# A change to a kernel

A Trainium2 kernel in Tile for eight cores. Each change is traced through the code before it is run; then its result is given, and at the end why.

## The inputs

From the reference program:

~~~python
D_MODEL = 2048
BATCH = 1
SEQ = 512
DEPTH = 1
D_MIX = D_MODEL
D_CONV = D_MIX // 2
CONV_WIDTH = 3
N_HEADS = 8
HEAD_DIM = 128
D_ATTN = N_HEADS * HEAD_DIM
N_KV_HEADS = 2
GQA_GROUP = N_HEADS // N_KV_HEADS
D_KV = N_KV_HEADS * HEAD_DIM
N_BRANCH = 3
CMP_LEN = 32
CMP_STRIDE = 16
CMP_HIDDEN = 256
SLC_LEN = 64
N_SLC = 16
WINDOW = 512
Q_BLOCK = 128
ROPE_THETA = 10000.0
D_FF = 4 * D_MODEL
EPS = 1e-6
FORCE_BONUS = 1e4
D_IN = 3 * D_CONV + D_ATTN + 2 * N_BRANCH * D_KV + N_BRANCH * N_HEADS
kernel_name = "hybrid_shortconv_nsa_adaln_block"
_drawn_inputs = setup_float32
def setup_float32(seed: int = 0) -> dict:
    key = jax.random.key(0)
    ks = jax.random.split(key, 24)
    f32 = jnp.float32
    def nrm(k, shape, s):
        return jax.random.normal(k, shape, f32) * s
    L = DEPTH
    return {
        "x": nrm(ks[0], (BATCH, SEQ, D_MODEL), 1.0),
        "c": nrm(ks[1], (BATCH, D_MODEL), 1.0),
        "w_ada": nrm(ks[2], (L, D_MODEL, 6 * D_MODEL), 0.5 * D_MODEL ** -0.5),
        "b_ada": nrm(ks[3], (L, 6 * D_MODEL), 0.02),
        "norm1_g": 1.0 + nrm(ks[4], (L, D_MODEL), 0.02),
        "w_in": nrm(ks[5], (L, D_MODEL, D_IN), D_MODEL ** -0.5),
        "conv_w": nrm(ks[6], (L, CONV_WIDTH, D_CONV), CONV_WIDTH ** -0.5),
        "conv_b": nrm(ks[7], (L, D_CONV), 0.02),
        "cmp_pe_k": nrm(ks[8], (L, CMP_LEN, HEAD_DIM), 0.1),
        "cmp_pe_v": nrm(ks[9], (L, CMP_LEN, HEAD_DIM), 0.1),
        "cmp_w1_k": nrm(ks[10], (L, CMP_LEN * HEAD_DIM, CMP_HIDDEN), (CMP_LEN * HEAD_DIM) ** -0.5),
        "cmp_w2_k": nrm(ks[11], (L, CMP_HIDDEN, HEAD_DIM), CMP_HIDDEN ** -0.5),
        "cmp_w1_v": nrm(ks[12], (L, CMP_LEN * HEAD_DIM, CMP_HIDDEN), (CMP_LEN * HEAD_DIM) ** -0.5),
        "cmp_w2_v": nrm(ks[13], (L, CMP_HIDDEN, HEAD_DIM), CMP_HIDDEN ** -0.5),
        "gnorm_conv_g": 1.0 + nrm(ks[14], (L, D_CONV), 0.02),
        "gnorm_attn_g": 1.0 + nrm(ks[15], (L, D_ATTN), 0.02),
        "w_out": nrm(ks[16], (L, D_MIX, D_MODEL), D_MIX ** -0.5),
        "norm2_g": 1.0 + nrm(ks[17], (L, D_MODEL), 0.02),
        "w_ff1": nrm(ks[18], (L, D_MODEL, D_FF), D_MODEL ** -0.5),
        "w_ff2": nrm(ks[19], (L, D_FF, D_MODEL), D_FF ** -0.5),
        "normf_g": 1.0 + nrm(ks[20], (D_MODEL,), 0.02),
    }
def setup_float32(seed=0):
    import zlib
    import numpy as np
    out = dict(_drawn_inputs(seed))
    spreads = {}
    factors = {'norm1_g': 7.133,
     'conv_b': 191.53,
     'cmp_pe_k': 8.0,
     'cmp_pe_v': 13.234,
     'gnorm_conv_g': 112.316,
     'gnorm_attn_g': 109.901,
     'norm2_g': 18.091,
     'normf_g': 24.011}
    for name, (base, spread) in spreads.items():
        noise = np.random.default_rng([zlib.crc32(name.encode()), seed]).standard_normal(out[name].shape)
        drawn = base * np.exp(spread * noise) if base else spread * noise
        out[name] = __import__('jax').numpy.asarray(drawn.astype(out[name].dtype))
    for name, factor in factors.items():
        out[name] = (out[name] * factor).astype(out[name].dtype)
    return out
def setup_inputs():
    return {k: jnp.asarray(v).astype(jnp.bfloat16) for k, v in setup_float32(0).items()}
~~~

## The kernel

This version passes the check below. Parts that the changes do not touch are left out, as marked.

~~~python
import numpy as np
import ml_dtypes
import concourse.bass as bass
from concourse import mybir
BF = mybir.dt.bfloat16
F32 = mybir.dt.float32
FP = mybir.dt.float16
ALU = mybir.AluOpType
ACT = mybir.ActivationFunctionType
AX = mybir.AxisListType
EPS = 1e-6
ALL = [list(range(8))]
EIGHT = ("core_a", "core_b", "hbm")
def input_shard_spec():
    return {
        "norm1_g": (None, EIGHT),
        "norm2_g": (None, EIGHT),
        "conv_w": (None, None, EIGHT),
        "conv_b": (None, EIGHT),
        "gnorm_conv_g": (None, EIGHT),
        "gnorm_attn_g": (None, EIGHT),
        "normf_g": (EIGHT,),
# ... lines 23 to 30 left out
def _tables():
# ... lines 32 to 41 left out
    for c in range(4):
        for n in range(31):
            cb[:, c, n] = np.where(16 * n + 31 <= c * 128 + p, 0.0, -1e9)
    tab = np.concatenate([cos, sin, rot, np.eye(128)], axis=1).astype(np.float16)
    msk = np.concatenate([causal, cb.reshape(128, 512), np.eye(128)], axis=1)
    return tab, msk.astype(ml_dtypes.bfloat16)
def kernel(tc, ins, outs):
    nc = tc.nc
    V, S, G, P, SP = nc.vector, nc.scalar, nc.gpsimd, nc.tensor, nc.sync
    out = outs[0]
    ET = mybir.EngineType
    tab_np, msk_np = _tables()
    d_tab = nc.inline_tensor(tab_np, name="tabs")
    d_msk = nc.inline_tensor(msk_np, name="masks")
    cc_np = np.zeros((8, 128, 2), np.float32)
    for r in range(8):
        e = 1.0 if [0, 0, 1, 1, 2, 3, 4, 5][r] % 2 == 0 else 0.0
        cc_np[r, :, 0] = e
        cc_np[r, :, 1] = 1.0 - e
    d_cc = nc.inline_tensor(cc_np, name="corec")
    pidA = S.partition_id()
    pidV = V.partition_id()
    chain = []
    def wload(o, i, depth=3):
        ins_ = SP.dma_start(out=o, in_=i)
        if len(chain) >= depth:
            tc.add_manual_dep(
                ins_.ins,
                chain[-depth].ins.name,
                mybir.DependencyInfo(mybir.DependencyClass.Sync, mybir.DependencyReason.DATA),
                reason="dma depth",
            )
        chain.append(ins_)
        return ins_
    pending = []
    def fill(ns):
        t = 0
        while pending and t < ns:
            try:
                t += next(pending[0])
            except StopIteration:
                pending.pop(0)
    def drain(gen):
        if gen in pending:
            while pending[0] is not gen:
                fill(1)
            while pending and pending[0] is gen:
                fill(1)
    with (
        tc.sbuf_pool(name="keep", bufs=1) as K,
        tc.psum_pool(name="ps", bufs=1) as PS,
        tc.manual_schedule(engines={ET.PE, ET.DVE, ET.Activation, ET.Pool}),
    ):
        def ps(tag, shape, dt=F32):
            n = {"mm": 2, "s": 3, "t": 2, "o": 1}[tag]
            return PS.tile(shape, dt, tag=tag, bufs=n, name="ps_" + tag)
        ident = K.tile([128, 128], BF, name="ident")
        idf = K.tile([128, 128], F32, name="idf")
        cc = K.tile([128, 2], F32, name="cc")
        mhalf = K.tile([128, 4], F32, name="mhalf")
        ones = K.tile([128, 1], BF, name="ones")
        wff1 = K.tile([128, 16, 1024], BF, name="wff1")
        vec = K.tile([128, 40], F32, name="vec")
        xo = K.tile([128, 4, 256], BF, name="xo")
        g12 = K.tile([128, 2, 256], BF, name="g12")
        nfB = K.tile([128, 256], F32, name="nfB")
        m2 = K.tile([128, 4], F32, name="m2")
        x1 = K.tile([128, 4, 256], F32, name="x1")
        e1 = K.tile([128, 8, 4], F32, name="e1")
        hb = K.tile([128, 4 * 8 * 259], BF, name="hb")
        hT = hb[:, 0:8192].bitcast(FP).rearrange("p (k t) -> p k t", k=16)
        h2T = hb[:].rearrange("p (c r f) -> p c r f", c=4, r=8)
        h2p = [K.tile([128, 259], BF, name=f"h2p{c}") for c in range(4)]
        x1b = [K.tile([128, 256], BF, name=f"x1b{c}") for c in range(4)]
        jk2 = K.tile([128, 256], BF, name="jk2")
        V.memset(mhalf[:], -0.5)
        V.memset(ones[:], 1.0)
        def rsq(o, ss, scale, tmp):
            V.tensor_scalar(out=tmp, in0=ss, scalar1=scale, scalar2=EPS, op0=ALU.mult, op1=ALU.add)
            G.tensor_tensor(out=o, in0=tmp, in1=mhalf[:, 0 : o.shape[-1]], op=ALU.pow)
        with tc.sbuf_pool(name="early", bufs=1) as E, tc.sbuf_pool(name="wk", bufs=2) as W:
            tab = E.tile([128, 1280], FP, name="tab")
            msk = E.tile([128, 640], BF, name="msk")
            cosT, sinT = tab[:, 0:512], tab[:, 512:1024]
            rotM, identF = tab[:, 1024:1152], tab[:, 1152:1280]
            causal = msk[:, 0:128]
            cmpb = msk[:, 128:640].rearrange("p (c n) -> p c n", c=4)
            ycA = E.tile([128, 8, 516], BF, name="ycA")
            yaA = [E.tile([128, 8, 129], BF, name=f"yaA{c}") for c in range(4)]
            wgA = E.tile([128, 8, 48], BF, name="wgA")
            kvA = E.tile([128, 8, 512], FP, name="kvA")
            hidA = E.tile([128, 8, 62], F32, name="hidA")
            ctx1 = tc.collective(
                replica_groups=ALL,
                shared_outs=[e1[:], wgA[:], kvA[:], hidA[:], ycA[:]]
                + [t[:] for t in yaA] + [hb[:]],
                sems=13,
            )
            cc1 = ctx1.__enter__()
            sem = list(cc1.sems)
            def ag(o, i, pat="R p f -> S p R f", a2a=False):
                s = sem.pop(0)
                kw = dict(rearrange=pat) if a2a else dict(repeat=pat)
                inc = cc1.remote_dma_broadcast_einops(o, i, remote_sem=s, **kw)
                cc1.wait_inc(s, inc, acquire=[o])
            crow = E.tile([16, 128], BF, name="crow")
            rows1 = E.tile([14, 128], BF, name="rows1")
            rows2 = E.tile([26, 128], BF, name="rows2")
            ada1 = E.tile([128, 16, 2, 256], BF, tag="b16", bufs=2, name="ada")
            x = E.tile([128, 4, 2048], BF, tag="b16", bufs=2, name="x")
            asrc = ins["w_ada"][0, :, :].rearrange("(k p) (j m) -> p k j m", p=128, j=6)
            S.dma_start(out=ident[:], in_=d_msk[:, 640:768])
            S.dma_start(out=crow[:], in_=ins["c"][0, :].rearrange("(k p) -> k p", p=128))
            warm = E.tile([128, 4], F32, name="warm")
            S.activation(warm[:], mhalf[:], ACT.Tanh)
            S.dma_start(out=rows1[12:14, :], in_=ins["norm1_g"][0, :].rearrange("(k p) -> k p", p=128))
            bsrc = ins["b_ada"][0, :].rearrange("(j s h m) -> h s j m", j=6, s=8, h=2)
            for h in range(2):
                S.dma_start(out=rows1[6 * h : 6 * h + 6, :], in_=bsrc[h, bass.ds(pidA, 1), :, :])
            def xload(c):
                wload(x[:, c, :], ins["x"][0, c * 128 : (c + 1) * 128, :])
            xload(0)
            pidS = SP.partition_id()
            xload(1)
            def ada_load(t, js):
                for kh in range(2):
                    for n, j in enumerate(js):
                        wload(
                            t[:, 8 * kh : 8 * kh + 8, n, :],
                            asrc[:, 8 * kh : 8 * kh + 8, j, bass.ds(pidS * 256, 256)],
                        )
            ada_load(ada1, [0, 1])
            for c in (2, 3):
                xload(c)
            wsrc = ins["w_in"][0, :, :].rearrange("(k p) n -> p k n", p=128)
            wkv = E.tile([128, 16, 256], BF, tag="w8", bufs=2, name="wkv")
            fsel = pidS // 2 + pidS // 5 + pidS // 7
            wkv_ = []
            for kh in range(2):
                wkv_ += [None]
                wkv_[kh] = wload(wkv[:, 8 * kh : 8 * kh + 8, :], wsrc[:, 8 * kh : 8 * kh + 8, bass.ds(4096 + fsel * 256, 256)])
            SP.dma_start(out=tab[:], in_=d_tab[:, :])
            SP.dma_start(out=cc[:], in_=d_cc[bass.ds(pidS, 1), :, :].rearrange("o p f -> (o p) f"))
            wgp = E.tile([128, 2, 24], BF, name="wgp")
            SP.dma_start(
                out=wgp[:],
                in_=ins["w_in"][0, bass.ds(pidS * 256, 256), 5632:5656].rearrange("(h p) n -> p h n", p=128),
            )
            wqc = [E.tile([128, 16, 128], BF, tag="wqc", bufs=4, name=f"wqc{n}") for n in range(4)]
            wload(wqc[0][:], wsrc[:, :, bass.ds(3072 + pidS * 128, 128)])
            isk = (pidS // 2) % 2 == 0
            isv = (pidS // 2) % 2 == 1
            def either(out_, k_, v_):
                a_ = SP.dma_start(out=out_, in_=k_, cond=isk)
                b_ = SP.dma_start(out=out_, in_=v_, cond=isv)
                tc.declare_no_dep(b_.ins, a_.ins, reason="only one of the two runs")
            either(rows2[8:24, :], ins["cmp_pe_k"][0, :, :], ins["cmp_pe_v"][0, :, :])
            cw1 = E.tile([128, 16, 256], BF, tag="w8", bufs=2, name="cw1")
            for kh in range(2):
                either(
                    cw1[:, 8 * kh : 8 * kh + 8, :],
                    *[
                        ins[nm][0, :, :].rearrange("(l p) n -> p l n", p=128)[:, 8 * kh : 8 * kh + 8, :]
                        for nm in ("cmp_w1_k", "cmp_w1_v")
                    ],
                )
            for n, off in ((1, 1024), (2, 2048)):
                for kh in range(2):
                    wload(
                        wqc[n][:, 8 * kh : 8 * kh + 8, :],
                        wsrc[:, 8 * kh : 8 * kh + 8, bass.ds(off + pidS * 128, 128)],
                    )
            SP.dma_start(out=msk[:], in_=d_msk[:, 0:640])
            wb_ = [
                wload(wqc[3][:, 8 * kh : 8 * kh + 8, :], wsrc[:, 8 * kh : 8 * kh + 8, bass.ds(pidS * 128, 128)])
                for kh in range(2)
            ]
            cw2 = E.tile([128, 2, 2, 128], BF, name="cw2")
            for n, nm in enumerate(("cmp_w2_k", "cmp_w2_v")):
                SP.dma_start(out=cw2[:, n, :, :], in_=ins[nm][0, :, :].rearrange("(t p) n -> p t n", p=128))
            ada2 = E.tile([128, 16, 2, 256], BF, tag="b16", bufs=2, name="ada2")
            ada_load(ada2, [2, 5])
            wout = E.tile([128, 16, 256], BF, tag="w8", bufs=2, name="wout")
            wosrc = ins["w_out"][0, :, :].rearrange("(k p) n -> p k n", p=128)
            for kh in range(2):
                wload(wout[:, 8 * kh : 8 * kh + 8, :], wosrc[:, 8 * kh : 8 * kh + 8, :])
            ada3 = E.tile([128, 16, 2, 256], BF, tag="b16", bufs=2, name="ada3")
            ada_load(ada3, [3, 4])
            f1src = ins["w_ff1"][0, :, :].rearrange("(k p) n -> p k n", p=128)
            for mp in range(4):
                for kh in range(2):
                    wload(
                        wff1[:, 8 * kh : 8 * kh + 8, 256 * mp : 256 * mp + 256],
                        f1src[:, 8 * kh : 8 * kh + 8, 256 * mp : 256 * mp + 256],
                        depth=2,
                    )
            def b_of(j):
                return vec[:, j : j + 7 : 6]
            def gemv(t, pg):
                for kt in range(16):
                    for n in range(2):
                        for h in range(2):
                            P.matmul(
                                pg[:, 2 * n + h : 2 * n + h + 1],
                                lhsT=t[:, kt, n, h * 128 : (h + 1) * 128], rhs=sc[:, kt : kt + 1],
                                start=(kt == 0 and n == 0 and h == 0), stop=(kt == 15 and n == 1 and h == 1),
                            )
                            yield 33
            def steps(g, n=1000):
                for _ in range(n):
                    if next(g, None) is None:
                        return
            rr = [W.tile([128, 1], F32, bufs=4, name="r") for _ in range(4)]
            jk = E.tile([128, 2048], BF, tag="jkz", name="jk")
            def xsq(c, na=1088):
                sa = W.tile([128, 1], F32, name="sa")
                sb = W.tile([128, 1], F32, name="sb")
                S.activation(jk[:, 0:na], x[:, c, 0:na], ACT.Square, accum_out=sa[:])
                V.scalar_tensor_tensor(
                    out=jk[:, na:2048], in0=x[:, c, na:2048], scalar=1.0, in1=x[:, c, na:2048],
                    op0=ALU.mult, op1=ALU.mult, accum_out=sb[:],
                )
                tmp = W.tile([128, 1], F32, name="tmp")
                V.tensor_scalar(out=tmp[:], in0=sb[:], scalar1=sa[:], scalar2=None, op0=ALU.add)
                rsq(rr[c][:], tmp[:], 1.0 / 2048, tmp[:])
            def xdg(c):
                dg = W.tile([128, 128], FP, name="dg")
                V.tensor_scalar(out=dg[:], in0=ident[:], scalar1=rr[c][:], scalar2=None, op0=ALU.mult)
                return dg
            def modulate(kt):
                R, h = kt // 2, kt % 2
                if kt % 4 == 3:
                    S.activation(
                        hT[:, kt, :], hT[:, kt, :], ACT.Identity, bias=e1[:, R, 2 + h : 3 + h],
                        scale=e1[:, R, h : h + 1],
                    )
                else:
                    V.tensor_scalar(
                        out=hT[:, kt, :], in0=hT[:, kt, :], scalar1=e1[:, R, h : h + 1],
                        scalar2=e1[:, R, 2 + h : 3 + h], op0=ALU.mult, op1=ALU.add,
                    )
            def xtrans(c, dg, then=None):
                for kq in range(4):
                    pt = ps("mm" if kq % 2 else "s", [128, 4, 128])
                    for k in range(4):
                        kt = 4 * kq + k
                        P.matmul(
                            pt[:, k, :], lhsT=x[:, c, kt * 128 : (kt + 1) * 128], rhs=dg[:],
                            start=True, stop=True,
                        )
                    dst = hT[:, 4 * kq : 4 * kq + 4, c * 128 : (c + 1) * 128]
                    if kq % 2 == 0:
                        S.copy(dst, pt[:])
                    else:
                        V.tensor_copy(dst, pt[:])
                    if then and kq:
                        for kt in range(4 * kq - 4, 4 * kq):
                            then(kt)
                if then:
                    for kt in range(12, 16):
                        then(kt)
            xsq(0)
            pc = ps("t", [128, 16], BF)
            P.transpose(pc[:], crow[:], ident[0:16, 0:16])
            cT = E.tile([128, 16], F32, name="cT")
            V.tensor_copy(cT[:], pc[:])
            th = E.tile([128, 16], F32, name="th")
            S.activation(th[:], cT[:], ACT.Tanh, scale=0.5)
            V.tensor_scalar(out=th[:], in0=th[:], scalar1=0.5, scalar2=0.5, op0=ALU.mult, op1=ALU.add)
            sc = E.tile([128, 16], FP, name="sc")
            V.tensor_tensor(out=sc[:], in0=th[:], in1=cT[:], op=ALU.mult)
            pv = ps("t", [128, 14], BF)
            P.transpose(pv[:], rows1[:], ident[0:14, 0:14])
            V.tensor_copy(vec[:, 0:14], pv[:])
            V.tensor_copy(idf[:], ident[:])
            xsq(1)
            pg = ps("t", [128, 4])
            e1p = E.tile([128, 4], F32, name="e1p")
            t1 = E.tile([128, 2], F32, name="t1")
            xtrans(0, xdg(0))
            ge1 = gemv(ada1, pg)
            steps(ge1, 32)
            S.dma_start(out=rows2[0:2, :], in_=ins["norm2_g"][0, :].rearrange("(k p) -> k p", p=128))
            S.dma_start(out=rows2[2:5, :], in_=ins["conv_w"][0, :, :])
            xtrans(1, xdg(1))
            steps(ge1)
            V.tensor_tensor(out=e1p[:, 2:4], in0=pg[:, 0:2], in1=b_of(0), op=ALU.add)
            V.tensor_tensor(out=t1[:], in0=pg[:, 2:4], in1=b_of(1), op=ALU.add)
            e1done = V.scalar_tensor_tensor(
                out=e1p[:, 0:2], in0=t1[:], scalar=1.0, in1=vec[:, 12:14], op0=ALU.add, op1=ALU.mult
            )
            tc.add_manual_dep(
                wkv_[0].ins, e1done.ins.name,
                mybir.DependencyInfo(mybir.DependencyClass.Sync, mybir.DependencyReason.DATA),
                reason="exchange first",
            )
            ag(e1[:], e1p[:])
            xsq(2)
            xsq(3)
            pwm = ps("o", [128, 512])
            for _ in range(7):
                P.matmul(pwm[:], lhsT=ident[:], rhs=x[:, 0, 0:512], start=True, stop=True)
            xtrans(2, xdg(2))
            xtrans(3, xdg(3), modulate)
            ag(wgA[:], wgp[:].rearrange("p h n -> p (h n)"))
            S.dma_start(out=rows2[5:6, :], in_=ins["conv_b"][:, :])
            S.dma_start(out=rows2[6:7, :], in_=ins["gnorm_conv_g"][:, :])
            S.dma_start(out=rows2[7:8, :], in_=ins["gnorm_attn_g"][:, :])
            S.dma_start(out=rows2[24:26, :], in_=ins["normf_g"][:].rearrange("(k p) -> k p", p=128))
            ckv = E.tile([128, 512], FP, tag="c1", name="ckv")
            skv = E.tile([128, 512], FP, tag="c2", name="skv")
            V.tensor_scalar(out=ckv[:], in0=cosT, scalar1=cc[:, 0:1], scalar2=cc[:, 1:2], op0=ALU.mult, op1=ALU.add)
            V.tensor_scalar(out=skv[:], in0=sinT, scalar1=cc[:, 0:1], scalar2=None, op0=ALU.mult)
            V.tensor_copy(xo[:], x[:, :, bass.ds(pidV * 256, 256)])
            def projg(w, pm):
                for kt in range(16):
                    P.matmul(pm[:], lhsT=w(kt), rhs=hT[:, kt, :], start=(kt == 0), stop=(kt == 15))
                    yield 263
            def rope1(pm, scale):
                u = W.tile([128, 512], FP, name="u")
                S.activation(u[:], pm[:], ACT.Copy, scale=scale)
                return u
            def rope2(u, co, si, dst):
                pr = ps("t", [128, 512])
                P.matmul(pr[:], lhsT=rotM, rhs=u[:], start=True, stop=True)
                a = W.tile([128, 512], FP, bufs=1, name="ra")
                b = W.tile([128, 512], FP, bufs=1, name="rb")
                V.tensor_tensor(out=a[:], in0=u[:], in1=co, op=ALU.mult)
                V.tensor_tensor(out=b[:], in0=pr[:], in1=si, op=ALU.mult)
                return V.tensor_tensor(out=dst, in0=a[:], in1=b[:], op=ALU.add)
            kvS = E.tile([128, 8, 512], FP, name="kvS")
            pm0 = ps("mm", [128, 512])
            steps(projg(lambda kt: wkv[:, kt, 0:128], pm0))
            u0 = rope1(pm0, 1.0)
            pm1 = ps("mm", [128, 512])
            g1_ = projg(lambda kt: wkv[:, kt, 128:256], pm1)
            steps(g1_, 5)
            rope2(u0, ckv[:], skv[:], kvS[:, 0, :])
            V.tensor_copy(kvS[:, 1:3, :], kvS[:, 0:1, :].to_broadcast([128, 2, 512]))
            G.tensor_copy(kvS[:, 3, :], kvS[:, 0, :])
            steps(g1_)
            u1_ = rope1(pm1, 1.0)
            pmq = ps("mm", [128, 512])
            gq = projg(lambda kt: wqc[0][:, kt, :], pmq)
            steps(gq, 2)
            rope2(u1_, ckv[:], skv[:], kvS[:, 4, :])
            V.tensor_copy(kvS[:, 5:7, :], kvS[:, 4:5, :].to_broadcast([128, 2, 512]))
            S.copy(kvS[:, 7, :], kvS[:, 4, :])
            ag(kvA[:], kvS[:], "R p S f -> S p R f", a2a=True)
            steps(gq)
            uq = rope1(pmq, 128.0 ** -0.5)
            Gt = E.tile([128, 2, 2, 128], FP, name="Gt")
            G.memset(Gt[:], 0.0)
            kvc = E.tile([128, 3, 512], FP, name="kvc")
            V.memset(kvc[:, 2, :], 0.0)
            for g in range(2):
                kvdone = V.tensor_copy(kvc[:, g, 0:496], kvS[:, 4 * g, bass.ds((pidV % 2) * 16, 496)])
            tc.add_manual_dep(
                wb_[0].ins, kvdone.ins.name,
                mybir.DependencyInfo(mybir.DependencyClass.Sync, mybir.DependencyReason.DATA),
                reason="exchange first",
            )
            pv2 = ps("t", [128, 26], BF)
            P.transpose(pv2[:], rows2[:], ident[0:26, 0:26])
            V.tensor_copy(vec[:, 14:40], pv2[:])
            V.tensor_copy(kvc[:, 2, 0:16], vec[:, 22:38])
            wg = E.tile([128, 16, 3], BF, name="wg")
            V.tensor_copy(wg[:], wgA[:].rearrange("p r (h n) -> p (r h) n", h=2)[:, :, bass.ds(pidV * 3, 3)])
            pgt = ps("t", [128, 4, 3])
            for c in range(4):
                for kt in range(16):
                    P.matmul(
                        pgt[:, c, :], lhsT=hT[:, kt, c * 128 : (c + 1) * 128], rhs=wg[:, kt, :],
                        start=(kt == 0), stop=(kt == 15),
                    )
            qT = E.tile([128, 512], FP, name="qT")
            rope2(uq, cosT, sinT, qT[:])
            gate = E.tile([128, 4, 3], F32, name="gate")
            S.activation(gate[:], pgt[:], ACT.Tanh, scale=0.5)
            V.tensor_scalar(out=gate[:], in0=gate[:], scalar1=0.5, scalar2=0.5, op0=ALU.mult, op1=ALU.add)
            vm = E.tile([128, 1], F32, name="vm")
            V.tensor_scalar(out=vm[:], in0=cmpb[:, 0, 0:1], scalar1=0.0, scalar2=None, op0=ALU.is_ge)
            V.tensor_tensor(out=gate[:, 0, 0:1], in0=gate[:, 0, 0:1], in1=vm[:], op=ALU.mult)
            hidS = E.tile([128, 8, 62], F32, name="hidS")
            phs = []
            for t in range(2):
# ... lines 428 to 435 left out
                pec = E.tile([128, 1], F32, name=f"pec{t}")
                V.tensor_copy(pec[:], ph[:, 62:63])
                for g in range(2):
                    V.tensor_scalar(
                        out=hidS[:, 4 * g : 4 * g + 4, 31 * t : 31 * t + 31],
                        in0=ph[:, 31 * g : 31 * g + 31].unsqueeze(1).to_broadcast([128, 4, 31]),
                        scalar1=pec[:], scalar2=None, op0=ALU.add,
                    )
            ag(hidA[:], hidS[:], "R p S f -> S p R f", a2a=True)
            ycp = E.tile([128, 516], BF, name="ycp")
            cv = {}
            def conv():
                pm = ps("mm", [128, 512])
                yield from projg(lambda kt: wqc[1][:, kt, :], pm)
                cv["uc"] = E.tile([128, 512], BF, tag="c1", name="ucs")
                S.copy(cv["uc"][:], pm[:])
                pm = ps("mm", [128, 512])
                yield from projg(lambda kt: wqc[2][:, kt, :], pm)
                cv["h"] = pm
                pm = ps("mm", [128, 512])
                yield from projg(lambda kt: wqc[3][:, kt, :], pm)
                cv["b"] = pm
            def conv1():
                vpad = E.tile([128, 514], BF, tag="c2", name="vpad")
                G.memset(vpad[:, 0:2], 0.0)
                V.tensor_tensor(out=vpad[:, 2:514], in0=cv["h"][:], in1=cv["uc"][:], op=ALU.mult)
                z = E.tile([128, 512], F32, tag="jkz", name="z")
                S.activation(z[:], vpad[:, 2:514], ACT.Identity, bias=vec[:, 19:20], scale=vec[:, 18:19])
                cv["z"], cv["v"] = z, vpad
            def conv2():
                z, vpad = cv["z"], cv["v"]
                for k in (1, 0):
                    V.scalar_tensor_tensor(
                        out=z[:], in0=vpad[:, k : k + 512], scalar=vec[:, 16 + k : 17 + k], in1=z[:],
                        op0=ALU.mult, op1=ALU.add,
                    )
            def conv3():
                z = cv["z"]
                V.tensor_tensor(out=z[:], in0=cv["b"][:], in1=z[:], op=ALU.mult)
                ysq = E.tile([128, 512], BF, tag="c1", name="ysq")
                S.activation(ysq[:], z[:], ACT.Square)
                V.tensor_scalar(out=ycp[:, 0:512], in0=z[:], scalar1=vec[:, 20:21], scalar2=None, op0=ALU.mult)
                conv.ysq = ysq
            def conv_end():
                pq = ps("t", [128, 4])
                for c in range(4):
                    P.matmul(
                        pq[:, c : c + 1], lhsT=conv.ysq[:, c * 128 : (c + 1) * 128], rhs=ones[:],
                        start=True, stop=True,
                    )
                V.tensor_copy(ycp[:, 512:516], pq[:])
                ag(ycA[:], ycp[:])
            def mod_g():
                cv["pg"] = ps("t", [128, 4])
                yield from gemv(ada2, cv["pg"])
            gcol = E.tile([128, 6], FP, name="gcol")
            def mod_g1():
                pg = cv["pg"]
                V.tensor_tensor(out=gcol[:, 0:2], in0=pg[:, 0:2], in1=b_of(2), op=ALU.add)
                V.tensor_tensor(out=gcol[:, 2:4], in0=pg[:, 2:4], in1=b_of(5), op=ALU.add)
                V.tensor_copy(gcol[:, 4:6], vec[:, 38:40])
            def mod_g2():
                for n in range(3):
                    pb = ps("t", [128, 256])
                    for h in range(2):
                        P.matmul(
                            pb[:, h * 128 : (h + 1) * 128],
                            lhsT=gcol[:, 2 * n + h : 2 * n + h + 1].to_broadcast([128, 128]), rhs=identF,
                            start=True, stop=True,
                        )
                    S.copy(g12[:, n, :] if n < 2 else nfB[:], pb[:])
            def fold1(kh):
                V.tensor_tensor(
                    out=wout[:, 4 * kh : 4 * kh + 4, :], in0=wout[:, 4 * kh : 4 * kh + 4, :],
                    in1=g12[:, 0:1, :].to_broadcast([128, 4, 256]), op=ALU.mult,
                )
            def mod_n2():
                pg = ps("t", [128, 4])
                yield from gemv(ada3, pg)
                V.tensor_tensor(out=m2[:, 2:4], in0=pg[:, 0:2], in1=b_of(3), op=ALU.add)
                t2 = E.tile([128, 2], F32, name="t2")
                V.tensor_tensor(out=t2[:], in0=pg[:, 2:4], in1=b_of(4), op=ALU.add)
                V.scalar_tensor_tensor(
                    out=m2[:, 0:2], in0=t2[:], scalar=1.0, in1=vec[:, 14:16], op0=ALU.add, op1=ALU.mult
                )
            g_conv, g_mg, g_n2 = conv(), mod_g(), mod_n2()
            pending += [g_conv]
            kcT = E.tile([128, 128], FP, name="kcT")
            vcm = E.tile([128, 128], FP, name="vcm")
            def gelu():
                hx = E.tile([128, 2, 62], F32, name="hx")
                ha = E.tile([128, 2, 62], F32, name="ha")
                V.tensor_tensor(out=hx[:], in0=hidA[:, 0:4:2, :], in1=hidA[:, 1:4:2, :], op=ALU.add)
                V.tensor_tensor(out=ha[:], in0=hx[:], in1=hx[:], op=ALU.mult)
                V.scalar_tensor_tensor(
                    out=ha[:], in0=ha[:], scalar=1.0 / 0.044715, in1=hx[:], op0=ALU.add, op1=ALU.mult
                )
                S.activation(ha[:], ha[:], ACT.Tanh, scale=0.7978845608028654 * 0.044715)
                return hx, ha
            def gelu2(hx, ha):
                V.scalar_tensor_tensor(
                    out=Gt[:, :, :, 0:31], in0=ha[:].rearrange("p k (t j) -> p k t j", t=2), scalar=1.0,
                    in1=hx[:].rearrange("p k (t j) -> p k t j", t=2), op0=ALU.add, op1=ALU.mult,
                )
            def cmp2():
                pk = ps("t", [128, 2, 128])
                for t in range(2):
                    P.matmul(pk[:, 0, :], lhsT=cw2[:, 0, t, :], rhs=Gt[:, 0, t, :], start=(t == 0), stop=(t == 1))
                for t in range(2):
                    P.matmul(pk[:, 1, :], lhsT=Gt[:, 1, t, :], rhs=cw2[:, 1, t, :], start=(t == 0), stop=(t == 1))
                S.activation(kcT[:], pk[:, 0, :], ACT.Copy, scale=0.5)
                S.activation(vcm[:], pk[:, 1, :], ACT.Copy, scale=0.5)
            kT = {1: kvA[:, 4, :], 2: kvA[:, 6, :]}
            vN = {}
            for b, sl in ((1, 5), (2, 7)):
                vN[b] = E.tile([128, 4, 128], FP, name=f"vN{b}")
            def vtrans():
                for b, sl in ((1, 5), (2, 7)):
                    pt = ps("t", [128, 4, 128], FP)
                    for kb in range(4):
                        P.transpose(pt[:, kb, :], kvA[:, sl, kb * 128 : (kb + 1) * 128], identF)
                    S.copy(vN[b][:], pt[:])
            st = [dict() for _ in range(4)]
            ptc = E.tile([128, 4, 128], BF, name="ptc")
            def a_s(c):
# ... lines 561 to 563 left out
                d["nm"] = W.tile([128, 2], F32, name="nm")
                d["rs"] = W.tile([128, 2], F32, name="rs")
                d["p"] = {}
                for b in (1, 2):
# ... lines 568 to 573 left out
                    pb = W.tile([128, n], BF, tag=f"pb{b}", name=f"pb{b}")
# ... lines 575 to 578 left out
            def a_d(c):
                d = st[c]
                V.reciprocal(d["rs"][:], d["rs"][:])
                V.tensor_tensor(out=d["rs"][:], in0=d["rs"][:], in1=gate[:, c, 1:3], op=ALU.mult)
                d["dg"] = {}
                for b in (1, 2):
                    dg = W.tile([128, 128], BF, tag="dgw", bufs=4, name="dgw")
                    V.tensor_scalar(
                        out=dg[:], in0=ident[:], scalar1=d["rs"][:, b - 1 : b], scalar2=None, op0=ALU.mult
                    )
                    d["dg"][b] = dg
            def a_t(c):
                d = st[c]
                d["pt"] = {}
                for b in (1, 2):
# ... lines 594 to 599 left out
                    pts = E.tile([128, (c + 1) * 128], BF, name=f"pts{c}{b}")
# ... lines 601 to 606 left out
            def x_s():
# ... lines 608 to 613 left out
                nm = E.tile([128, 4], F32, name="nmc")
                rs = E.tile([128, 4], F32, name="rsc")
                V.tensor_reduce(out=nm[:], in_=sp[:], axis=AX.X, op=ALU.max, negate=True)
                pc_ = E.tile([128, 4, 128], BF, name="pcmp")
# ... lines 618 to 622 left out
            def x_d():
                rs = cm["rs"]
                V.reciprocal(rs[:], rs[:])
                V.tensor_tensor(out=rs[:], in0=rs[:], in1=gate[:, :, 0], op=ALU.mult)
                cm["dg"] = []
                for c in range(4):
                    dg = W.tile([128, 128], BF, tag="dgc", bufs=4, name="dgc")
                    V.tensor_scalar(out=dg[:], in0=ident[:], scalar1=rs[:, c : c + 1], scalar2=None, op0=ALU.mult)
                    cm["dg"].append(dg)
            def x_t():
                pt = ps("t", [128, 4, 128])
                for c in range(4):
                    P.matmul(pt[:, c, :], lhsT=cm["p"][:, c, :], rhs=cm["dg"][c][:], start=True, stop=True)
                S.copy(ptc[:], pt[:])
            def a_o(c):
# ... lines 638 to 646 left out
                d["yap"] = W.tile([128, 129], BF, bufs=4, name="yap")
                d["sq"] = W.tile([128, 128], BF, bufs=4, name="sq")
                S.activation(d["sq"][:], po[:], ACT.Square)
                S.activation(d["yap"][:, 0:128], po[:], ACT.Copy, scale=vec[:, 21:22])
            def a_q(c):
                d = st[c]
                pq = ps("o", [128, 1])
                P.matmul(pq[:], lhsT=d["sq"][:], rhs=ones[:], start=True, stop=True)
                V.tensor_copy(d["yap"][:, 128:129], pq[:])
                ag(yaA[c][:], d["yap"][:])
# ... lines 657 to 704 left out
            rc = E.tile([128, 4], F32, name="rc")
            sc4 = E.tile([128, 4], F32, name="sc4")
            tc4 = E.tile([128, 4], F32, name="tc4")
            def r2_of(hf):
                s2 = K.tile([128, 2], F32, name=f"s2{hf}")
                r2 = K.tile([128, 2], F32, name=f"r2{hf}")
                V.tensor_reduce(
                    out=s2[:], in_=h2T[:, 2 * hf : 2 * hf + 2, :, 258], axis=AX.X, op=ALU.add
                )
                rsq(r2[:], s2[:], 1.0 / 2048, s2[:])
                return r2
            def o_c(c):
                pw = ps("mm" if c < 2 else "s", [128, 2, 256])
# ... lines 718 to 742 left out
            def o_x(c):
                d = st[c]
                V.scalar_tensor_tensor(
                    out=x1[:, c, :], in0=d["pw"][:, 1, :], scalar=ra[:, c : c + 1], in1=d["u1"],
                    op0=ALU.mult, op1=ALU.add,
                )
            def o_t(c):
                px = ps("t", [128, 2, 128], BF)
                for h in range(2):
                    P.transpose(px[:, h, :], x1b[c][:, h * 128 : (h + 1) * 128], ident[:])
                V.tensor_scalar(
                    out=h2p[c][:, 0:128], in0=px[:, 0, :], scalar1=m2[:, 0:1], scalar2=None, op0=ALU.mult,
                )
                S.activation(h2p[c][:, 129:257], px[:, 1, :], ACT.Copy, scale=m2[:, 1:2])
                ag(h2T[:, c, :, :], h2p[c][:])
            ra = E.tile([128, 4], F32, name="ra1")
            sa4 = E.tile([128, 4], F32, name="sa4")
            ta4 = E.tile([128, 4], F32, name="ta4")
# ... lines 761 to 764 left out
            def ra_of(c):
                V.tensor_reduce(
                    out=sa4[:, c : c + 1], in_=yaA[c][:, :, 128:129].rearrange("p r c -> p c r"),
                    axis=AX.X, op=ALU.add,
                )
                rsq(ra[:, c : c + 1], sa4[:, c : c + 1], 1.0 / 1024, ta4[:, c : c + 1])
# ... lines 771 to 791 left out
        with tc.sbuf_pool(name="late", bufs=1) as L, tc.sbuf_pool(name="wk2", bufs=2) as W:
            wff2 = L.tile([128, 64, 256], BF, name="wff2")
# ... lines 794 to 796 left out
            aT = [L.tile([128, 8, 8, 256], BF, name=f"aT{h}") for h in range(2)]
            fA = [L.tile([128, 8, 257], BF, name=f"fA{c}") for c in range(4)]
            r2B = L.tile([128, 4, 128], F32, name="r2B")
            shw = L.tile([128, 8], F32, name="shw")
            with tc.collective(
                replica_groups=ALL, shared_outs=[t[:] for t in aT] + [t[:] for t in fA], sems=12
            ) as cc1:
                sem = list(cc1.sems)
                def ag2(o, i, pat):
                    s = sem.pop(0)
                    inc = cc1.remote_dma_broadcast_einops(o, i, remote_sem=s, repeat=pat)
                    cc1.wait_inc(s, inc, acquire=[o])
                def r2_bc(hf, r2):
                    pr = ps("t", [128, 2, 128])
                    for c in range(2):
                        P.matmul(
                            pr[:, c, :], lhsT=r2[:, c : c + 1].to_broadcast([128, 128]), rhs=idf[:],
                            start=True, stop=True,
                        )
                    S.copy(r2B[:, 2 * hf : 2 * hf + 2, :], pr[:])
                def f1(hf, m):
                    w = 129 if hf == 0 else 128
                    pf = ps("mm", [128, 2, w])
                    for kt in range(16):
                        R, h = kt // 2, kt % 2
                        P.matmul(
                            pf[:], lhsT=wff1[:, kt, m * 128 : (m + 1) * 128],
                            rhs=h2T[:, 2 * hf : 2 * hf + 2, R, 129 * h : 129 * h + w],
                            start=(kt == 0), stop=(kt == 15),
                        )
                    return pf
                def f1e(hf, m, pf, dst):
                    if hf == 0:
                        V.tensor_copy(shw[:, m : m + 1], pf[:, 0, 128:129])
                    t = W.tile([128, 2, 128], F32, name="t")
                    V.tensor_tensor(
                        out=t[:], in0=pf[:, :, 0:128], in1=r2B[:, 2 * hf : 2 * hf + 2, :], op=ALU.mult
                    )
                    rl = W.tile([128, 256], F32, name="rl")
                    S.activation(rl[:], t[:].rearrange("p a b -> p (a b)"), ACT.Relu, bias=shw[:, m : m + 1])
                    V.tensor_tensor(out=dst, in0=rl[:], in1=rl[:], op=ALU.mult)
                fold = iter(range(16))
                def fold2():
                    q = next(fold, None)
                    if q is not None:
                        V.tensor_tensor(
                            out=wff2[:, 4 * q : 4 * q + 4, :], in0=wff2[:, 4 * q : 4 * q + 4, :],
                            in1=g12[:, 1:2, :].to_broadcast([128, 4, 256]), op=ALU.mult,
                        )
                for hf in range(2):
                    for mp in range(4):
                        ap_ = W.tile([128, 2, 256], BF, tag="ap", bufs=3, name="ap")
# ... lines 849 to 864 left out
                for c in range(4):
                    hf, off = c // 2, (c % 2) * 128
                    pf = ps("mm", [128, 256])
# ... lines 868 to 873 left out
                    tt = W.tile([128, 256], F32, name="tt")
                    V.tensor_tensor(out=tt[:], in0=pf[:], in1=x1[:, c, :], op=ALU.add)
                    fp = W.tile([128, 257], BF, name="fp")
                    jk3 = W.tile([128, 256], BF, name="jk3")
# ... lines 878 to 881 left out
                    sf = W.tile([128, 1], F32, name="sf")
                    rf = W.tile([128, 1], F32, name="rf")
# ... lines 884 to 888 left out
                    for q in range(2):
                        fo = W.tile([128, 4, 256], BF, bufs=4, name="fo")
# ... lines 891 to 899 left out
~~~

## The check

Each version is built for the chip and then run in the instruction-level simulator with its race detector on. The run must end, and the outputs must be finite and agree with the reference within bounds. A version can fail by a data race, a semaphore race, a deadlock, NaN or inf, wrong values, a read of memory that it has not written, or a refusal by the build. The simulator fills memory that was never written with NaN and refuses most reads of bytes that still belong to an earlier tile. Tile gives a tile its slot at its first write; tiles of one tag take their slots in the order in which the code first writes them, while other ready work may be reordered; a deadlock over slots is found when the kernel is built.

## Change 1, to the kernel above

~~~diff
--- before.py
+++ after.py
@@ -131,11 +131,12 @@
             wgA = E.tile([128, 8, 48], BF, name="wgA")
             kvA = E.tile([128, 8, 512], FP, name="kvA")
             hidA = E.tile([128, 8, 62], F32, name="hidA")
+            xnA = E.tile([128, 2, 8, 512], FP, tag="b16", bufs=2, name="xnA")
             ctx1 = tc.collective(
                 replica_groups=ALL,
-                shared_outs=[e1[:], wgA[:], kvA[:], hidA[:], ycA[:]]
+                shared_outs=[xnA[:], e1[:], wgA[:], kvA[:], hidA[:], ycA[:]]
                 + [t[:] for t in yaA] + [hb[:]],
-                sems=13,
+                sems=15,
             )
             cc1 = ctx1.__enter__()
             sem = list(cc1.sems)
@@ -148,7 +149,9 @@
             rows1 = E.tile([14, 128], BF, name="rows1")
             rows2 = E.tile([26, 128], BF, name="rows2")
             ada1 = E.tile([128, 16, 2, 256], BF, tag="b16", bufs=2, name="ada")
-            x = E.tile([128, 4, 2048], BF, tag="b16", bufs=2, name="x")
+            xs = E.tile([128, 2, 512], BF, name="xs")
+            xnS = E.tile([128, 2, 512], FP, name="xnS")
+            pairF = E.tile([128, 128], F32, name="pairF")
             asrc = ins["w_ada"][0, :, :].rearrange("(k p) (j m) -> p k j m", p=128, j=6)
             S.dma_start(out=ident[:], in_=d_msk[:, 640:768])
             S.dma_start(out=crow[:], in_=ins["c"][0, :].rearrange("(k p) -> k p", p=128))
@@ -158,11 +161,13 @@
             bsrc = ins["b_ada"][0, :].rearrange("(j s h m) -> h s j m", j=6, s=8, h=2)
             for h in range(2):
                 S.dma_start(out=rows1[6 * h : 6 * h + 6, :], in_=bsrc[h, bass.ds(pidA, 1), :, :])
-            def xload(c):
-                wload(x[:, c, :], ins["x"][0, c * 128 : (c + 1) * 128, :])
-            xload(0)
+            SP.dma_start(out=tab[:], in_=d_tab[:, :])
             pidS = SP.partition_id()
-            xload(1)
+            for h in range(2):
+                SP.dma_start(
+                    out=xs[64 * h : 64 * h + 64, :, :],
+                    in_=ins["x"][0, bass.ds(pidS * 64, 64), :].rearrange("t (q h c) -> h t q c", q=2, h=2)[h],
+                )
             def ada_load(t, js):
                 for kh in range(2):
                     for n, j in enumerate(js):
@@ -171,8 +176,6 @@
                             asrc[:, 8 * kh : 8 * kh + 8, j, bass.ds(pidS * 256, 256)],
                         )
             ada_load(ada1, [0, 1])
-            for c in (2, 3):
-                xload(c)
             wsrc = ins["w_in"][0, :, :].rearrange("(k p) n -> p k n", p=128)
             wkv = E.tile([128, 16, 256], BF, tag="w8", bufs=2, name="wkv")
             fsel = pidS // 2 + pidS // 5 + pidS // 7
@@ -180,7 +183,6 @@
             for kh in range(2):
                 wkv_ += [None]
                 wkv_[kh] = wload(wkv[:, 8 * kh : 8 * kh + 8, :], wsrc[:, 8 * kh : 8 * kh + 8, bass.ds(4096 + fsel * 256, 256)])
-            SP.dma_start(out=tab[:], in_=d_tab[:, :])
             SP.dma_start(out=cc[:], in_=d_cc[bass.ds(pidS, 1), :, :].rearrange("o p f -> (o p) f"))
             wgp = E.tile([128, 2, 24], BF, name="wgp")
             SP.dma_start(
@@ -195,6 +197,9 @@
                 a_ = SP.dma_start(out=out_, in_=k_, cond=isk)
                 b_ = SP.dma_start(out=out_, in_=v_, cond=isv)
                 tc.declare_no_dep(b_.ins, a_.ins, reason="only one of the two runs")
+            SP.dma_start(
+                out=xo[:], in_=ins["x"][0, :, bass.ds(pidS * 256, 256)].rearrange("(c p) m -> p c m", p=128)
+            )
             either(rows2[8:24, :], ins["cmp_pe_k"][0, :, :], ins["cmp_pe_v"][0, :, :])
             cw1 = E.tile([128, 16, 256], BF, tag="w8", bufs=2, name="cw1")
             for kh in range(2):
@@ -251,56 +256,28 @@
                 for _ in range(n):
                     if next(g, None) is None:
                         return
-            rr = [W.tile([128, 1], F32, bufs=4, name="r") for _ in range(4)]
-            jk = E.tile([128, 2048], BF, tag="jkz", name="jk")
-            def xsq(c, na=1088):
-                sa = W.tile([128, 1], F32, name="sa")
-                sb = W.tile([128, 1], F32, name="sb")
-                S.activation(jk[:, 0:na], x[:, c, 0:na], ACT.Square, accum_out=sa[:])
-                V.scalar_tensor_tensor(
-                    out=jk[:, na:2048], in0=x[:, c, na:2048], scalar=1.0, in1=x[:, c, na:2048],
-                    op0=ALU.mult, op1=ALU.mult, accum_out=sb[:],
-                )
-                tmp = W.tile([128, 1], F32, name="tmp")
-                V.tensor_scalar(out=tmp[:], in0=sb[:], scalar1=sa[:], scalar2=None, op0=ALU.add)
-                rsq(rr[c][:], tmp[:], 1.0 / 2048, tmp[:])
-            def xdg(c):
-                dg = W.tile([128, 128], FP, name="dg")
-                V.tensor_scalar(out=dg[:], in0=ident[:], scalar1=rr[c][:], scalar2=None, op0=ALU.mult)
-                return dg
+            jk = E.tile([128, 2, 512], BF, tag="jkz", name="jk")
+            sab = E.tile([128, 2], F32, name="sab")
+            rr = E.tile([128, 1], F32, name="rr")
+            tmp1 = E.tile([128, 1], F32, name="tmp1")
+            V.memset(pairF[:], 0.0)
+            for a in range(2):
+                for b in range(2):
+                    V.tensor_copy(pairF[64 * a : 64 * a + 64, 64 * b : 64 * b + 64], ident[64 * a : 64 * a + 64, 64 * a : 64 * a + 64])
             def modulate(kt):
                 R, h = kt // 2, kt % 2
+                j = (kt % 4) * 128 + ((kt // 4) % 2) * 64
+                src = xnA[:, kt // 8, :, j : j + 64]
+                dst = hT[:, kt, :].rearrange("p (r t) -> p r t", r=8)
                 if kt % 4 == 3:
                     S.activation(
-                        hT[:, kt, :], hT[:, kt, :], ACT.Identity, bias=e1[:, R, 2 + h : 3 + h],
-                        scale=e1[:, R, h : h + 1],
+                        dst, src, ACT.Identity, bias=e1[:, R, 2 + h : 3 + h], scale=e1[:, R, h : h + 1]
                     )
                 else:
                     V.tensor_scalar(
-                        out=hT[:, kt, :], in0=hT[:, kt, :], scalar1=e1[:, R, h : h + 1],
+                        out=dst, in0=src, scalar1=e1[:, R, h : h + 1],
                         scalar2=e1[:, R, 2 + h : 3 + h], op0=ALU.mult, op1=ALU.add,
                     )
-            def xtrans(c, dg, then=None):
-                for kq in range(4):
-                    pt = ps("mm" if kq % 2 else "s", [128, 4, 128])
-                    for k in range(4):
-                        kt = 4 * kq + k
-                        P.matmul(
-                            pt[:, k, :], lhsT=x[:, c, kt * 128 : (kt + 1) * 128], rhs=dg[:],
-                            start=True, stop=True,
-                        )
-                    dst = hT[:, 4 * kq : 4 * kq + 4, c * 128 : (c + 1) * 128]
-                    if kq % 2 == 0:
-                        S.copy(dst, pt[:])
-                    else:
-                        V.tensor_copy(dst, pt[:])
-                    if then and kq:
-                        for kt in range(4 * kq - 4, 4 * kq):
-                            then(kt)
-                if then:
-                    for kt in range(12, 16):
-                        then(kt)
-            xsq(0)
             pc = ps("t", [128, 16], BF)
             P.transpose(pc[:], crow[:], ident[0:16, 0:16])
             cT = E.tile([128, 16], F32, name="cT")
@@ -310,20 +287,35 @@
             V.tensor_scalar(out=th[:], in0=th[:], scalar1=0.5, scalar2=0.5, op0=ALU.mult, op1=ALU.add)
             sc = E.tile([128, 16], FP, name="sc")
             V.tensor_tensor(out=sc[:], in0=th[:], in1=cT[:], op=ALU.mult)
+            S.activation(jk[:, 0, :], xs[:, 0, :], ACT.Square, accum_out=sab[:, 0:1])
+            V.scalar_tensor_tensor(
+                out=jk[:, 1, :], in0=xs[:, 1, :], scalar=1.0, in1=xs[:, 1, :],
+                op0=ALU.mult, op1=ALU.mult, accum_out=sab[:, 1:2],
+            )
+            pss = ps("t", [128, 1])
+            for n in range(2):
+                P.matmul(pss[:], lhsT=pairF[:], rhs=sab[:, n : n + 1], start=(n == 0), stop=(n == 1))
+            rsq(rr[:], pss[:], 1.0 / 2048, tmp1[:])
+            dg = E.tile([128, 128], FP, name="dg")
+            V.tensor_scalar(out=dg[:], in0=ident[:], scalar1=rr[:], scalar2=None, op0=ALU.mult)
+            for q in range(2):
+                pt = ps("mm", [128, 4, 128])
+                for k in range(4):
+                    P.matmul(
+                        pt[:, k, :], lhsT=xs[:, q, k * 128 : (k + 1) * 128], rhs=dg[:], start=True, stop=True
+                    )
+                (S.copy, V.tensor_copy)[q](xnS[:, q, :], pt[:].rearrange("p k t -> p (k t)"))
+            ag(xnA[:, 0, :, :], xnS[:, 0, :])
             pv = ps("t", [128, 14], BF)
             P.transpose(pv[:], rows1[:], ident[0:14, 0:14])
             V.tensor_copy(vec[:, 0:14], pv[:])
-            V.tensor_copy(idf[:], ident[:])
-            xsq(1)
             pg = ps("t", [128, 4])
             e1p = E.tile([128, 4], F32, name="e1p")
             t1 = E.tile([128, 2], F32, name="t1")
-            xtrans(0, xdg(0))
             ge1 = gemv(ada1, pg)
             steps(ge1, 32)
             S.dma_start(out=rows2[0:2, :], in_=ins["norm2_g"][0, :].rearrange("(k p) -> k p", p=128))
             S.dma_start(out=rows2[2:5, :], in_=ins["conv_w"][0, :, :])
-            xtrans(1, xdg(1))
             steps(ge1)
             V.tensor_tensor(out=e1p[:, 2:4], in0=pg[:, 0:2], in1=b_of(0), op=ALU.add)
             V.tensor_tensor(out=t1[:], in0=pg[:, 2:4], in1=b_of(1), op=ALU.add)
@@ -331,18 +323,18 @@
                 out=e1p[:, 0:2], in0=t1[:], scalar=1.0, in1=vec[:, 12:14], op0=ALU.add, op1=ALU.mult
             )
             tc.add_manual_dep(
-                wkv_[0].ins, e1done.ins.name,
+                wkv_[1].ins, e1done.ins.name,
                 mybir.DependencyInfo(mybir.DependencyClass.Sync, mybir.DependencyReason.DATA),
                 reason="exchange first",
             )
             ag(e1[:], e1p[:])
-            xsq(2)
-            xsq(3)
+            ag(xnA[:, 1, :, :], xnS[:, 1, :])
+            V.tensor_copy(idf[:], ident[:])
             pwm = ps("o", [128, 512])
             for _ in range(7):
-                P.matmul(pwm[:], lhsT=ident[:], rhs=x[:, 0, 0:512], start=True, stop=True)
-            xtrans(2, xdg(2))
-            xtrans(3, xdg(3), modulate)
+                P.matmul(pwm[:], lhsT=identF, rhs=tab[:, 0:512], start=True, stop=True)
+            for kt in range(16):
+                modulate(kt)
             ag(wgA[:], wgp[:].rearrange("p h n -> p (h n)"))
             S.dma_start(out=rows2[5:6, :], in_=ins["conv_b"][:, :])
             S.dma_start(out=rows2[6:7, :], in_=ins["gnorm_conv_g"][:, :])
@@ -352,9 +344,8 @@
             skv = E.tile([128, 512], FP, tag="c2", name="skv")
             V.tensor_scalar(out=ckv[:], in0=cosT, scalar1=cc[:, 0:1], scalar2=cc[:, 1:2], op0=ALU.mult, op1=ALU.add)
             V.tensor_scalar(out=skv[:], in0=sinT, scalar1=cc[:, 0:1], scalar2=None, op0=ALU.mult)
-            V.tensor_copy(xo[:], x[:, :, bass.ds(pidV * 256, 256)])
-            def projg(w, pm):
-                for kt in range(16):
+            def projg(w, pm, k0=0, k1=16):
+                for kt in range(k0, k1):
                     P.matmul(pm[:], lhsT=w(kt), rhs=hT[:, kt, :], start=(kt == 0), stop=(kt == 15))
                     yield 263
             def rope1(pm, scale):
@@ -371,11 +362,14 @@
                 return V.tensor_tensor(out=dst, in0=a[:], in1=b[:], op=ALU.add)
             kvS = E.tile([128, 8, 512], FP, name="kvS")
             pm0 = ps("mm", [128, 512])
-            steps(projg(lambda kt: wkv[:, kt, 0:128], pm0))
+            pm1 = ps("mm", [128, 512])
+            for k in range(2):
+                steps(projg(lambda kt: wkv[:, kt, 0:128], pm0, 8 * k, 8 * k + 8))
+                g1_ = projg(lambda kt: wkv[:, kt, 128:256], pm1, 8 * k, 8 * k + 8)
+                steps(g1_, 8 if k == 0 else 4)
             u0 = rope1(pm0, 1.0)
-            pm1 = ps("mm", [128, 512])
-            g1_ = projg(lambda kt: wkv[:, kt, 128:256], pm1)
-            steps(g1_, 5)
+            wg = E.tile([128, 16, 3], BF, name="wg")
+            V.tensor_copy(wg[:], wgA[:].rearrange("p r (h n) -> p (r h) n", h=2)[:, :, bass.ds(pidV * 3, 3)])
             rope2(u0, ckv[:], skv[:], kvS[:, 0, :])
             V.tensor_copy(kvS[:, 1:3, :], kvS[:, 0:1, :].to_broadcast([128, 2, 512]))
             G.tensor_copy(kvS[:, 3, :], kvS[:, 0, :])
@@ -405,8 +399,6 @@
             P.transpose(pv2[:], rows2[:], ident[0:26, 0:26])
             V.tensor_copy(vec[:, 14:40], pv2[:])
             V.tensor_copy(kvc[:, 2, 0:16], vec[:, 22:38])
-            wg = E.tile([128, 16, 3], BF, name="wg")
-            V.tensor_copy(wg[:], wgA[:].rearrange("p r (h n) -> p (r h) n", h=2)[:, :, bass.ds(pidV * 3, 3)])
             pgt = ps("t", [128, 4, 3])
             for c in range(4):
                 for kt in range(16):
~~~

### Trace

1. The diff, hunk by hunk.
   - Pools: `xnA` [128,2,8,512] fp16 is added on tag `b16`, at the head of `shared_outs`; `sems` goes 13→15.
   - `x` goes; `xs`, `xnS`, `pairF` come.
   - Loads: `tab` moves up; two `xs` DMAs replace four `x` loads; `xo` becomes a DMA.
   - Statistics: the `xsq`/`xdg`/`xtrans` code goes; `jk` shrinks; `sab`, `rr`, `tmp1`, `pairF` are built.
   - `modulate` reads `xnA`. New block: squares, `pss` on PSUM tag "t", `dg`, transposes on tag "mm", `ag(xnA[:, 0])`.
   - The manual dependency moves to `wkv_[1]`; `ag(xnA[:, 1])` follows e1's; the warm-up matmul operands change.
   - `projg` takes k0,k1; pm0 and pm1 interleave; `wg` moves up.

2. Semaphores. Old calls of `ag`: e1, wgA, kvA, hidA, ycA make 5, yaA makes 4, h2T makes 4, so 13. Two xnA halves make 15, equal to `sems=15`. Each call pops its own semaphore in the same program order on every core, so no wait can be met by another call's increment.

3. Slots of `b16`. xnA is 2·8·512·2 = 16384 bytes and ada1 is 16·2·256·2 = 16384, so the two slots hold xnA and ada1. Can ada2 or ada3 land on xnA while a peer still writes? Each half has a wait with `acquire=[o]`, and `modulate` reads after it, for kt 0..7 from half 0 and 8..15 from half 1. Once those reads finish, all eight peers' writes have landed. The local outgoing data is `xnS`, not xnA. If instead the collective held xnA to its end, ada2 would follow ada1 and ada3 would follow ada2. The gemv of ada2 does not need ada3, so no cycle appears either way.

4. Layout of `xs`. `"t (q h c) -> h t q c"` with q=2, h=2 gives c=512. Partition 64h+t holds feature q·1024+h·512+c of token 64·pid+t. Both DMAs together write all 128 partitions.

5. Row sums. `pairF[64a+i, 64b+j] = ident[64a+i, 64a+j]`, which is 1 when i=j, so all four blocks are diagonal. `pss[m]` sums `sab[k, n]` over k equal to m modulo 64 and over n=0,1. For m=3 this adds partitions 3 and 67 in both columns: 4·512 = 2048 features. The scale 1/2048 fits. Both matmul operands are F32, and `rsq` reads PSUM on V and only SBUF on G (`tmp1`, `mhalf`). The rule that GpSimd cannot touch PSUM, stated in the Trainium skill's PSUM page, is kept. `sab` columns are both written by `accum_out` first.

6. Transposes. `pt[:, k, 64h+t]` is feature q·1024+h·512+k·128+row, times rr, since `dg` is diagonal. The index of that feature tile is 8q+4h+k. `modulate` uses q=kt//8, h=(kt//4)%2, k=kt%4.
   - kt=0: j=0, half 0.
   - kt=6: j=2·128+64=320, half 0, h=1, k=2, and 4+2=6.
   - kt=15: j=3·128+64=448, half 1, and 8+4+3=15.
   
   Source and destination are [128,8,64]; r is the sending core, token 64r+t. This matches `hT`. e1's column R=kt//2 is unchanged. Four `start=True` matmuls share a bank, but none accumulates, so clearing bits loses nothing.

7. PSUM tags. On "t" with two buffers: pc, pss, pv, pg. pv needs pc, read by `cT`; pg needs pss, read by `rsq`; both reads are issued earlier. On "mm": pt0, pt1, pm0, pm1, pmq. pmq takes pm0's slot, read by `rope1` before the rest of pm1 is issued. No matmul waits on a later read.

8. Interleaved projection. k=0: pm0 kt 0..7, pm1 kt 0..7. k=1: pm0 8..15, pm1 8..11 by `steps(g1_, 4)`. The later `steps(g1_)` runs 12..15 with stop at 15. A matmul precedes each yield, so eight steps issue eight. pm0 and pm1 are two live tiles and so lie in different banks; one start does not clear the other's bits.

9. Waits and cycles. `wkv_[1]` waits for `e1done`, which needs ada1, rows1, crow, ident, and earlier V work needing `xs`; all are loaded before `wkv_[1]` on SP or from S. `wgp` follows `wkv_[1]`, so V's earlier `wg` read waits on peers' wgp sends, none of which needs that V read. `ag(wgA)` precedes the read. Sends of xnA and e1 need no received data. No cycle is found.

10. Moved reads. `identF` and `tab` in the warm-up are written by the early `tab` DMA, and both operands are fp16. `xo` is [128,4,256] from rows c·128+p, columns pid·256, the same bytes as the removed copy. `idf` is written well before `r2_bc`. `jk` (2048 bytes) and `z` (2048) share jkz in turn.

11. Space. E: jkz −2048, xs +2048, xnS +2048, pairF +512, dg +256, three small tiles +96, so +2912. W: r −128, sa/sb/tmp −192, dg −512, so −832. Net is about +2080. Printed tiles before, padded to 32 bytes and with `pb` at 512 columns assumed: K about 63584, E about 132896, W about 13376, total 209856. After: about 211936 against about 208 KiB. This is within about 1 KiB, and tiles in o_c, a_s and other left-out lines cannot be counted; `d["u1"]` may be a slice of an existing tile or a new one. The printed lines do not exceed the limit, but the margin is thin.

12. Weighing. Indices, semaphores, slots and PSUM order all close. The riskiest new access is the remote write into xnA on a shared tag; it is closed by `cc1.wait_inc(s, inc, acquire=[o])` ahead of the reads, with no peer write left afterwards. The one open matter is a space refusal that the printed lines do not show. The forecast is a pass.

Verdict before the run: it passes the check (chance of passing: 75 in 100).

### Result

The version passed the check.

## Why change 1 passed

A near version deadlocked:

~~~text
concourse.bass_interp.DeadlockException: Deadlock detected!
Core 0, ins I-197, InstDMACopy from kernel.py::66 deadlocked waiting for instruction I-463, InstTensorCopy from kernel.py::394 to complete in instruction I-197
Core 0, ins I-198, InstDMACopy from kernel.py::66 deadlocked waiting for instruction I-197, InstDMACopy from kernel.py::66 to start in instruction I-198
Core 0, ins I-203, InstDMACopy from kernel.py::66 deadlocked waiting for instruction I-198, InstDMACopy from kernel.py::66 to start in instruction I-203
Core 0, ins I-208, InstDMACopy from kernel.py::66 deadlocked waiting for instruction I-204, InstDMACopy from kernels/tile_own_6b55
~~~

From that version to this one:

~~~diff
--- before.py
+++ after.py
@@ -132,7 +132,8 @@
             kvA = E.tile([128, 8, 512], FP, name="kvA")
             hidA = E.tile([128, 8, 62], F32, name="hidA")
+            xnA = E.tile([128, 2, 8, 512], FP, tag="b16", bufs=2, name="xnA")
             ctx1 = tc.collective(
                 replica_groups=ALL,
-                shared_outs=[wff1[:], e1[:], wgA[:], kvA[:], hidA[:], ycA[:]]
+                shared_outs=[xnA[:], e1[:], wgA[:], kvA[:], hidA[:], ycA[:]]
                 + [t[:] for t in yaA] + [hb[:]],
                 sems=15,
@@ -151,7 +152,4 @@
             xs = E.tile([128, 2, 512], BF, name="xs")
             xnS = E.tile([128, 2, 512], FP, name="xnS")
-            xnA = wff1[:, 0:8, :].rearrange("p a b -> p (a b)").bitcast(FP).rearrange(
-                "p (q r f) -> p q r f", q=2, r=8
-            )
             pairF = E.tile([128, 128], F32, name="pairF")
             asrc = ins["w_ada"][0, :, :].rearrange("(k p) (j m) -> p k j m", p=128, j=6)
~~~

The dangerous place is where the bytes of `xnA` come from. Here they come from `xnA = E.tile([128, 2, 8, 512], FP, tag="b16", bufs=2, name="xnA")`, named in `shared_outs` before the first weight load. The near version instead built `xnA` as a view of `wff1[:, 0:8, :]`.

The `wload(wff1...)` calls stand in the code above `ag(xnA[:, 0, :, :], ...)`. Tile orders writes to the same bytes by code order, so that exchange had to follow the loads. The loads sit on the SP queue behind `wb_[0]`, which a manual dependency ties to `kvdone`. `kvdone` needs `kvS`, then `hT`, then `xnA`, whose reads in `modulate` wait, through `acquire=[o]`, for the count that the exchange brings: a ring.

The message fits. I-197, a DMA from `wload`'s line, waits for I-463, an InstTensorCopy, to complete; these are `wb_[0]` and `kvdone`. Counted through the hunk headers, line 394 of the near version is the `kvdone` copy, and `wb_[0]` is the only load that a manual dependency ties to it. I-198 and I-203 wait in turn for the earlier DMAs to start; the rest is cut off.

With its own slot, claimed ahead of `ada2` and `ada3` as the pass suggests, the exchange depends on no load behind `wb_[0]`, and `ada2` and `ada3` reuse `b16` only after the readers finish. The deciding rule comes from the code's order together with Tile's write-after-write tracking.

On a chip. No chip run of this version is shown, and a pass in the simulator leaves that open.

The trace in hindsight. The forecast was right. Step 3 decided it, with step 9 for the waits, but step 9 did not name the ring through `wff1` that the separate tile avoids. Step 3's "the two slots hold xnA and ada1" rested on a guess: that entering the collective claims the slot, although `ag(xnA[:, 0, :, :], ...)` stands after the `ada2` and `ada3` loads in the code. The pass is consistent with that.

Recounted: 5+4+4 = 13 plus 2 gives 15 semaphores. Space is 63584+132896+13376 = 209856, plus 2080 is 211936, which leaves about 900 bytes below about 212,800. Step 11's `pb` width and its uncounted tiles rested on left-out lines; the build settles that doubt.

To carry over. When an exchange buffer is moved onto the bytes of another tile, list the writes to those bytes that stand earlier in the code, and check whether their queue waits, through a manual dependency, on a result of the exchange itself.
